# A change to a kernel

A Trainium2 kernel in Tile. Each change is traced through the code before it is run; then its result is given, and at the end why.

## The inputs

From the reference program:

~~~python
D_MODEL = 1024
BATCH = 1
SEQ = 512
DEPTH = 1
CHUNK = 128
A_GROUPS = 8
A_WIDTH = 1024
A_GROUP_DIM = A_WIDTH // A_GROUPS
N_HEADS = 8
N_KV_HEADS = 2
HEAD_DIM = 128
IDX_HEADS = 8
IDX_DIM = 64
TOPK_MAX = 256
Q_BLOCK = 128
ROPE_THETA = 500000.0
ROT_DIM = HEAD_DIM // 4
IDX_ROT_DIM = IDX_DIM // 4
D_FF = -(-8 * D_MODEL // (3 * 256)) * 256
EPS = 1e-6
NEG_INF = -1e30
IN_SIZES = (A_WIDTH, A_WIDTH, N_HEADS * HEAD_DIM, N_KV_HEADS * HEAD_DIM,
            N_KV_HEADS * HEAD_DIM, IDX_HEADS * IDX_DIM, IDX_DIM, IDX_HEADS,
            D_MODEL, D_MODEL)
IN_COLS = sum(IN_SIZES)
kernel_name = "hybrid_gated_gmlp_dsa_block"
_drawn_inputs = setup_inputs
def setup_inputs(seed: int = 0) -> dict:
    key = jax.random.key(seed)
    ks = jax.random.split(key, 24)
    f32 = jnp.float32
    nrm = lambda k_, shape, scale: jax.random.normal(k_, shape, f32) * scale
    d = D_MODEL
    x = jax.random.normal(ks[0], (BATCH, SEQ, d), f32)
    c = jax.random.normal(ks[1], (BATCH, d), f32)
    offset = jax.random.randint(ks[2], (BATCH, 1), 0, 1024, dtype=jnp.int32)
    positions = offset + jnp.arange(SEQ, dtype=jnp.int32)[None, :]
    return {
        "x": x,
        "c": c,
        "positions": positions,
        "w_ada": nrm(ks[3], (DEPTH, d, 6 * d), 0.5 * d ** -0.5),
        "b_ada": nrm(ks[4], (DEPTH, 6 * d), 0.02),
        "norm1_g": 1.0 + nrm(ks[5], (DEPTH, d), 0.02),
        "w_in": nrm(ks[6], (DEPTH, d, IN_COLS), d ** -0.5),
        "gmlp_ln_g": 1.0 + nrm(ks[7], (DEPTH, A_WIDTH), 0.02),
        "gmlp_ln_b": nrm(ks[8], (DEPTH, A_WIDTH), 0.02),
        "gmlp_w_s": nrm(ks[9], (DEPTH, A_GROUPS, CHUNK, CHUNK), 0.5 * CHUNK ** -0.5),
        "gmlp_b_s": 1.0 + nrm(ks[10], (DEPTH, A_GROUPS, CHUNK), 0.02),
        "idx_k_ln_g": 1.0 + nrm(ks[11], (DEPTH, IDX_DIM), 0.02),
        "idx_k_ln_b": nrm(ks[12], (DEPTH, IDX_DIM), 0.02),
        "w_proj_a": nrm(ks[13], (DEPTH, A_WIDTH, d), A_WIDTH ** -0.5),
        "w_proj_b": nrm(ks[14], (DEPTH, N_HEADS * HEAD_DIM, d), (N_HEADS * HEAD_DIM) ** -0.5),
        "w_out": nrm(ks[15], (DEPTH, d, d), d ** -0.5),
        "norm2_g": 1.0 + nrm(ks[16], (DEPTH, d), 0.02),
        "w_ffn_in": nrm(ks[17], (DEPTH, d, 2 * D_FF), d ** -0.5),
        "w_ffn_out": nrm(ks[18], (DEPTH, D_FF, d), D_FF ** -0.5),
        "final_norm_g": 1.0 + nrm(ks[19], (d,), 0.02),
    }
def setup_inputs(seed=0):
    import zlib
    import numpy as np
    out = dict(_drawn_inputs(seed))
    spreads = {}
    factors = {'b_ada': 2.858,
     'norm1_g': 8.0,
     'gmlp_ln_g': 8.0,
     'gmlp_ln_b': 8.0,
     'gmlp_b_s': 8.0,
     'idx_k_ln_g': 8.0,
     'idx_k_ln_b': 8.0,
     'norm2_g': 8.0,
     'final_norm_g': 2.837}
    for name, (base, spread) in spreads.items():
        noise = np.random.default_rng([zlib.crc32(name.encode()), seed]).standard_normal(out[name].shape)
        drawn = base * np.exp(spread * noise) if base else spread * noise
        out[name] = __import__('jax').numpy.asarray(drawn.astype(out[name].dtype))
    for name, factor in factors.items():
        out[name] = (out[name] * factor).astype(out[name].dtype)
    return out
~~~

## The kernel

This version passes the check below. Parts that the changes do not touch are left out, as marked.

~~~python
import math
from collections import deque
from contextlib import ExitStack
import concourse.bass as bass
import concourse.tile as tile
from concourse import mybir
from concourse._compat import with_exitstack
F32 = mybir.dt.float32
F32R = mybir.dt.float32r
I32 = mybir.dt.int32
AF = mybir.ActivationFunctionType
OP = mybir.AluOpType
AX = mybir.AxisListType
S = 512
D = 1024
# ... lines 16 to 24 left out
def _plan():
# ... lines 26 to 29 left out
    four = range(0, 1024, 256)
    return {
        "w_in": [(k, 1, ((3072, 256), (2048, 512))) for k in range(8)]
        + quads(*(c + k for k in (0, 4168, 5192) for c in four), 3584, 3840, 2560, 2816)
        + [(k0, nk, ((3328, 256), (4096, 72))) for k0, nk in ((0, 3), (3, 3), (6, 2))] + pairs(1024, 1536),
# ... lines 35 to 50 stand in the diff
    T, V, A, P, SY = nc.tensor, nc.vector, nc.scalar, nc.gpsimd, nc.sync
# ... lines 52 to 58 stand in the diff
        for k0, nk, cols_ in _plan()[name]:
            m = 128 * nk * sum(n for _, n in cols_)
# ... lines 61 to 68 stand in the diff
        n = math.prod(dims)
        pad = (256 - HOME[tag]) % 256 or 192 if tag in HOME else 0
        t = pool.tile([128, n + pad // 4], dt, name=name, tag=tag, bufs=1)
        o = (off - HOME.get(tag, 0)) % 256 // 4
        letters = "abcd"[:len(dims)]
# ... lines 74 to 80 stand in the diff
        return bass.AP(tensor=vec.tensor, offset=vec.offset, ap=[[0, 128], [1, n]])
    def mm3(o, wl, rl, start, stop, **kw):
        (wh, wlo), (rh, rlo) = wl, rl
        T.matmul(o, wh, rh, start=start, stop=False, **kw)
        T.matmul(o, wh, rlo, start=False, stop=False, **kw)
        T.matmul(o, wlo, rh, start=False, stop=stop, **kw)
    stream, wseq, chunk = [], [], {}
    st = dict(prep=0, limit=1 << 30)
    RAWB = 3
    mrot = [0]
    def add_w(src, kts, c0, n, lo=None, where=None):
        stream.append(dict(kind="w", src=src, kts=kts, c0=c0, n=n, lo=lo or V, where=where))
        wseq.append(len(stream) - 1)
        return len(stream) - 1
    def add_m(dma, fn, early=False, mid=True):
        stream.append(dict(kind="m", fn=fn, dma=dma, early=early, mid=not early and mid))
        return len(stream) - 1
    def issue(i):
        e = stream[i]
        if e["kind"] == "m" and e["early"]:
            k = mrot[0]
            mrot[0] += 1
            raw = s2pair(k % 8, F32).rearrange("p a n -> p (a n)")
        elif e["kind"] == "m" and e["mid"]:
            raw = mid.tile([128, 1024], F32, name="mraw", tag=e["mid"], bufs=1)
        else:
            raw = base.tile([128, 1024], F32, name="raw", tag="raw", bufs=RAWB)
        e["raw"] = raw
        if e["kind"] == "m":
            e["dma"](raw)
# ... lines 111 to 113 left out
        SY.dma_start(raw[:, :nk * n], e["src"](k0, nk, e["c0"] if isinstance(e["c0"], tuple) else ((e["c0"], n),)))
    def prep(i):
        e = stream[i]
        if e["kind"] == "m":
            e["fn"](e["raw"])
            return
        m = len(e["kts"]) * e["n"]
        if e["where"] is None:
            hi = base.tile([128, 1024], F32R, name="hi", tag="hi", bufs=3)
            lo = base.tile([128, 1024], F32R, name="lo", tag="lo", bufs=3)
        elif isinstance(e["where"], tuple):
            hi, lo = (at_line(base, t, (1024,), F32R, "wx") for t in e["where"])
        else:
            t = at_line(ffn[0], e["where"], (2, 1024), F32R, "wx", 128 * (e["where"] == "E1"))
            hi, lo = t[:, 0], t[:, 1]
        if i == W1[0]:
            V.tensor_copy(hi[:, :m], e["raw"][:, :m])
        else:
            A.activation(hi[:, :m], e["raw"][:, :m], AF.Copy)
        if e["lo"] == "later":
            e["do"] = lambda: V.tensor_sub(lo[:, :m], e["raw"][:, :m], f(hi[:, :m]))
        else:
            e["lo"].tensor_sub(lo[:, :m], e["raw"][:, :m], f(hi[:, :m]))
        chunk[i] = (e["view"](hi), e["view"](lo))
    def ensure(upto):
        upto = min(upto, len(stream) - 1, st["limit"] - 1)
        while True:
            for i in range(st["prep"], min(st["prep"] + 16, len(stream), st["limit"])):
                if "raw" in stream[i]:
                    continue
                if room(i):
                    issue(i)
                elif stream[i]["kind"] == "w" or not stream[i]["mid"]:
                    break
            if st["prep"] > upto:
                break
            prep(st["prep"])
            st["prep"] += 1
    def room(i):
        e = stream[i]
        pend = stream[st["prep"]:i]
        if e["kind"] == "m" and e["early"]:
            return sum(p["kind"] == "m" for p in pend) < 8
        if e["kind"] == "m" and e["mid"]:
            return all(p["kind"] == "w" for p in pend) and len(pend) <= 1
        return sum(p["kind"] == "w" or not (p["early"] or p["mid"]) for p in pend) < RAWB
    def get(i, ahead=2):
# ... lines 161 to 168 stand in the diff
    freq = cols[:, 58:59]
    ident = tiny.tile([128, 128], F32, name="ident")
    mid_stack = ExitStack()
# ... lines 172 to 179 stand in the diff
    for k in range(8):
        at_line(base, f"S2_{k}", (1024,), F32, "home")
    base.tile([128, 16], F32, name="fill")
    vmid.tile([128, 16], F32, name="fill")
    def s2pair(k, dt=F32R, name="s2"):
# ... lines 185 to 231 stand in the diff
            ids.append(add_w(src, list(range(k0, min(K, k0 + 4))), c0, n,
                             P if pool == 2 or pool and k0 % 8 == 0 else V, where.pop(0) if where else None))
            for _ in range(nm if isinstance(nm, int) else nm[k0 // 4]):
                m = next(mods, None) if mods is not None else None
                if m is not None:
                    add_m(*m, mid=mods is mm_ and mraw)
        return ids
    W1M, W1 = [], []
    mods1 = [iter([mod_row(0, kt), mod_row(1, kt)]) for kt in range(8)]
    for c in "00w11w22w33w44w55w66w77w":
        if c == "w":
            W1.append(add_w(w_in, [len(W1)], ((3072, 256), (2048, 512)), 768, "later"))
        else:
            W1M.append(add_m(*next(mods1[int(c)]), True))
    W_Q = [group(w_in, 3584 + 256 * g) for g in range(2)]
# ... lines 247 to 253 stand in the diff
    mm_ = mods_mid()
    W_AV = [[add_w(w_in, [k0, k0 + 1], 1024 + 512 * h, 512, V if k0 % 4 else P) for k0 in range(0, 8, 2)] for h in range(2)]
    W_AU = [group(w_in, 256 * g, pool=2) for g in range(4)]
    W_GA, W_PA = [], []
    for g in range(4):
        W_GA.append(group(w_in, 4168 + 256 * g, mods=mm_, pool=2))
        W_PA.append(group(w_pa, 256 * g, mods=mm_, pool=2, nm=(1, g < 3)))
# ... lines 261 to 271 stand in the diff
    wsum = {n: dram.tile([11 * 128, 512], F32, name=f"wsum{n}") for n in (1, 2, 3, 4)}
    W_Z = {}
    def wsum_at(n, c):
        k = 1 + (c < 5)
        return wsum[n][256 * c:256 * c + 128 * k].rearrange("(p r) n -> p (r n)", r=k)
    def add_z(key):
        W_Z[key] = []
        for c in range(NZ):
            if key in wsum:
                src, k0, c0 = (lambda k0, nk, _, key=key, c=c: wsum_at(key, c)), 2 * c, 0
            else:
                src, k0, c0 = w_ffn_out, KZ[key[0]][2 * c], key[1] * 512
            W_Z[key].append(add_w(src, [k0, k0 + 1][:1 + (c < 5)], c0, 512,
# ... lines 285 to 287 left out
    def wsum_steps():
        def step(c, *moves):
            def fn():
                for n, add, src in moves:
                    if isinstance(src, tuple):
                        src = w_ffn_out(KZ[src[0]][2 * c], 1 + (c < 5), ((512 * src[1], 512),))
                    else:
                        src = wsum_at(src, c)
                    if add:
                        P.dma_start(wsum_at(n, c), src, max_dma_last_dim=4096, accum_op=OP.add)
                    else:
                        P.dma_start(wsum_at(n, c), src, max_dma_last_dim=4096)
            return fn
# ... lines 301 to 304 left out
        return [fn for k in range(0, len(order), 4) for fn in order[k:k + 4] + [None]]
    wsteps = wsum_steps()
    def wstep():
        fn = wsteps.pop(0) if wsteps else None
        if fn:
            k = 20 + sum(w is not None for w in wsteps)
            t = sm[:, k:k + 1]
            A.activation(t, cols[:, 58:59], AF.Copy)
            P.tensor_copy(t, t)
            fn()
    assert next(mm_, None) is None
    sec_done = []
    tick = [0]
    xt = []
    for i in range(4):
        t = base.tile([128, D], F32, name=f"x{i}", tag=f"X{i}", bufs=1)
        SY.dma_start(t, x[i * 128:(i + 1) * 128, :])
# ... lines 322 to 331 stand in the diff
    onesr = tiny.tile([128, 128], F32R, name="onesr")
    P.memset(mhalf, -0.5)
    P.memset(ones, 1.0)
    V.tensor_copy(onesr, ones)
    def t512(name, dt=F32):
        return base.tile([128, 512], dt, name=name, tag="t512", bufs=3)
    def rstd(dst, src, n, scale):
        P.tensor_scalar(dst, src, scale, EPS, op0=OP.mult, op1=OP.add)
        P.tensor_tensor(dst, dst, mhalf[:, :n], op=OP.pow)
    def split(hi, lo, src):
        A.activation(hi, src, AF.Copy)
        V.tensor_sub(lo, src, f(hi))
# ... lines 344 to 346 left out
    ch = chain.append
    ch(lambda: V.tensor_copy(posf, posi))
    ch(lambda: V.tensor_scalar(ang, posf, freq, None, op0=OP.mult))
    ch(lambda: V.tensor_scalar(nl, ang, float(1.0 / (2 * math.pi)), MAGIC, op0=OP.mult, op1=OP.add))
    ch(lambda: V.tensor_scalar(nl, nl, -MAGIC, None, op0=OP.add))
    ch(lambda: V.tensor_scalar(nh, nl, MAGIC * 2048.0, None, op0=OP.add))
    ch(lambda: V.tensor_scalar(nh, nh, -MAGIC * 2048.0, None, op0=OP.add))
    ch(lambda: V.tensor_sub(nl, nl, nh))
    for pi, which in ((0, nh), (0, nl), (1, nh), (1, nl), (2, nh), (2, nl), (3, nh)):
        ch(lambda pi=pi, which=which: V.scalar_tensor_tensor(ang, which, -TWO_PI[pi], ang, op0=OP.mult, op1=OP.add))
    for cmp, sgn in ((OP.is_gt, -1.0), (OP.is_lt, 1.0)):
        ch(lambda cmp=cmp, sgn=sgn: V.tensor_scalar(t0, ang, -sgn * math.pi, sgn * 2 * math.pi, op0=cmp, op1=OP.mult))
        ch(lambda: V.tensor_add(ang, ang, t0))
    ch(lambda: V.tensor_scalar(ang, ang, 3.1415925, -3.1415925, op0=OP.min, op1=OP.max))
    ch(lambda: V.scalar_tensor_tensor(nl, ang, -1.0, ang, op0=OP.mult, op1=OP.max))
    ch(lambda: V.tensor_scalar(nl, nl, -1.0, math.pi / 2, op0=OP.mult, op1=OP.add))
    sn = mid.tile([128, 4, 128], F32, name="sn", tag="A2", bufs=1)
    tab = {"i": mid.tile([128, 2, S], F32, name="tab_i", tag="G2", bufs=1),
           "q": mid.tile([128, 2, S], F32, name="tab_q", tag="G3", bufs=1)}
    P.memset(tab["i"][:, 0], 1.0)
    P.memset(tab["i"][:, 1], 0.0)
    def sines():
        A.activation(sn[:, 0:3:2], nl[:, None, :].to_broadcast([128, 2, 128]), AF.Sin)
        A.activation(sn[:, 1], ang, AF.Sin, scale=-1.0)
        A.activation(sn[:, 3], ang, AF.Sin)
    def table_dma(kind, b):
        o = slice(b * 128, (b + 1) * 128)
        for h in range(2):
            if kind == "q":
                P.dma_start(tab["q"][h * 16:(h + 1) * 16, :, o], sn[b * 32:b * 32 + 16, 2 * h:2 * h + 2, :])
            else:
                for q in range(2):
                    P.dma_start(tab["i"][q * 64 + h * 8:q * 64 + h * 8 + 8, :, o],
                                sn[b * 32:b * 32 + 16:2, 2 * h:2 * h + 2, :])
    def run_chain(n):
        for _ in range(n):
# ... lines 383 to 411 stand in the diff
    hw = [sw(k, F32R, f"h{k}") for k in range(4)]
# ... lines 413 to 419 stand in the diff
            T.transpose(pt[:, i * 128:(i + 1) * 128], xt[i][:, kt * 128:(kt + 1) * 128], ident)
        return pt
    def stage_E(kt, pt):
        g, sh = G1[:, 1, kt:kt + 1], G1[:, 0, kt:kt + 1]
# ... lines 424 to 439 stand in the diff
    def scale_x(i, c0, c1):
# ... lines 441 to 465 stand in the diff
    pk = [bank(4, "k0"), bank(5, "k1")]
    pq = [bank(i, f"q{i}") for i in range(4)]
    outs = pk + pq
    FIRST = [min(2 * kt + 3, 15) for kt in range(8)]
    BEHIND = [min(2 * kt + 4, 15) for kt in range(8)]
    ensure(W1M[2])
    for kt in range(8):
        hi, lo = chunk[W1[kt]]
        V.tensor_sub(hT[kt][1], hfs[kt], f(hT[kt][0]))
        ensure(W1M[FIRST[kt]])
        if kt < 7:
            ensure(W1[kt + 1])
        wl = [(hi[:, 0, m * 128:(m + 1) * 128], lo[:, 0, m * 128:(m + 1) * 128]) for m in range(6)]
        hh, hl = hT[kt]
        kw = dict(skip_group_check=True)
        for m in range(6):
            T.matmul(outs[m], wl[m][0], hh, start=kt == 0, stop=False, **kw)
        for m in range(6):
            T.matmul(outs[m], wl[m][1], hh, start=False, stop=False, **kw)
        if kt < 7:
            nx = stage_T(kt + 1)
        for m in range(6):
            T.matmul(outs[m], wl[m][0], hl, start=False, stop=kt == 7, **kw)
        if kt < 7:
            stream[W1[kt + 1]]["do"]()
            ensure(W1M[BEHIND[kt]])
            stage_E(kt + 1, nx)
            if kt == 0:
# ... lines 494 to 500 stand in the diff
            SY.dma_start(triu, consts)
            for b in range(4):
                table_dma("q", b)
            for b in range(1, 4):
# ... lines 505 to 509 left out
    def rope_a(key, v, kind, m, t0=0):
        sh = t512("sh")[:m, t0:]
# ... lines 512 to 518 left out
    kf = mid.tile([128, 2, S], F32, name="kf", tag="A0", bufs=1)
    qif = [mid.tile([128, 2, S], F32, name=f"qif{i}", tag=f"G{i}", bufs=1) for i in range(2)]
    qi_h = [s2pair(k, F32R, "qih") for k in (0, 1)]
    qi_l = [s2pair(k, F32R, "qil") for k in (2, 3)]
    qf = [base.tile([128, 2, S], F32, name=f"qf{g}", tag=f"X{g}", bufs=1) for g in range(4)]
# ... lines 524 to 530 left out
    def qi_b(m, first):
        v = qif[m // 2][:, m % 2, 128:]
        e, o = qi_h[m // 2][:, m % 2, 128:], qi_l[m // 2][:, m % 2, 128:]
        if first:
# ... lines 535 to 580 left out
    def ki_a():
        p = kp[0]
        kr.append(mid.tile([128, S], F32, name="kr", tag="A1", bufs=1))
        A.activation(kr[0], p, AF.Identity, scale=igc, bias=ibc)
# ... lines 585 to 615 left out
        P.affine_select(d, d, pattern=[[-1, 128]], compare_op=OP.is_ge, fill=fill, base=0, channel_multiplier=1)
# ... lines 617 to 629 left out
    def run_bg(us):
        while bg and us > 0:
            cost, fn = bg.popleft()
            fn()
            us -= cost
    def opt_b(ids, K, rhs, banks, evac, per_chunk=None, post=None, midway=None, step=None, ahead=2, t0=0):
        pb = [bank(b, "pb") for b in banks]
        for i in ids:
            if per_chunk:
                per_chunk()
            hi, lo = get(i, ahead)
# ... lines 641 to 657 left out
    def opt_a_mm(o, tk, hi, lo, kts, lhs, K, first=True):
        for j, kt in enumerate(kts):
# ... lines 660 to 688 left out
    def q_tasks():
        s = qstep[0]
        qstep[0] += 1
        for fn in QT.get(s, []):
            fn()
# ... lines 694 to 698 left out
    def vki():
        pv.extend(bank(b, f"pv{i}") for i, b in enumerate((4, 5, 2, 3)))
        for ci, i in enumerate(W_VKI):
            q_tasks()
            hi, lo = get(i)
            kts = stream[i]["kts"]
            for tk in range(4):
                for j, kt in enumerate(kts):
                    a = tuple(t[:, tk * 128:(tk + 1) * 128] for t in hT[kt])
                    mm3(pv[tk][:, :328], a, (hi[:, j], lo[:, j]), kt == 0, kt == 7)
# ... lines 709 to 725 left out
    vg = [mid.tile([128, 2, D], F32, name=f"vg{i}", tag=f"P{i}", bufs=1) for i in range(2)]
    lng = mid.tile([128, D], F32, name="lng", tag="G0", bufs=1)
    lnb = mid.tile([128, D], F32, name="lnb", tag="G1", bufs=1)
    ws = mid.tile([128, 8, 128], F32, name="ws", tag="A0", bufs=1)
# ... lines 730 to 736 stand in the diff
        P.dma_start(late["bsb"], bass.AP(tensor=gmlp_b_s.tensor, offset=gmlp_b_s.offset,
                                         ap=[[0, 128], [128, 8], [1, 128]]))
    def ws_mask():
        late["wmT"] = mid.tile([128, 8, 128], F32, name="wmT", tag="G2", bufs=1)
        V.tensor_tensor(late["wmT"], ws, triu[:, None, :].to_broadcast([128, 8, 128]), op=OP.mult)
# ... lines 742 to 748 left out
    for _ in range(16):
        bg.append((1.4, topk_max))
        bg.append((1.4, topk_replace))
    for i in (3, 2, 1):
        bg.append((0.5, lambda i=i: topk_end(i)))
    mva = tiny.tile([128, 4, 2], F32, name="mva")
# ... lines 755 to 760 left out
    for h in range(2):
        pb = [bank(k, "pav") for k in range(4)]
        for i in W_AV[h]:
            for fn in VT.get(vs, []):
                fn()
# ... lines 766 to 773 left out
            hi, lo = get(i)
            for tk in range(4):
                opt_a_mm(pb[tk], tk, hi, lo, stream[i]["kts"], hT, 8)
# ... lines 777 to 837 left out
    AS = {}
# ... lines 839 to 890 left out
    def at_soft_a(u):
        i, hp = aun[u]
        n = (i + 1) * 128
        if u % 3 == 2:
            pt = [t512("pt"), t512("pt")]
        else:
            t = mid.tile([128, 2, S], F32, name="pt", tag=f"A{u % 3}", bufs=1)
            pt = [t[:, 0], t[:, 1]]
# ... lines 899 to 904 left out
    def at_exp(u):
        i, hp = aun[u]
        n = (i + 1) * 128
        pt, mx = AS["p", u]
        for e in range(2):
            A.activation(pt[e][:, :n], pt[e][:, :n], AF.Exp, scale=SCALE, bias=mx[:, 2 + e:3 + e],
                         accum_out=mx[:, 4 + e:5 + e])
    def at_soft_b(u):
        i, hp = aun[u]
        n = (i + 1) * 128
        pt, mx = AS["p", u]
# ... lines 916 to 918 left out
    def at_T(u):
        i, hp = aun[u]
        pt, _ = AS["p", u]
# ... lines 922 to 950 left out
    def gb_part(n, ahead=2):
        for k in range(gbn[0], min(gbn[0] + n, 32)):
            g, kt = divmod(k, 8)
            i = W_GB[g][kt // 4]
            hi, lo = get(i, ahead)
# ... lines 956 to 992 left out
    mbank[0] = 6
    for g in range(4):
        A.activation(gbt[g], gbt[g], AF.Sigmoid)
    for i in range(4):
        xt[i] = base.tile([128, D], F32, name=f"xr{i}", tag=f"X{i}", bufs=1)
# ... lines 998 to 1060 left out
        for fn in O_STEPS.pop(0):
# ... lines 1062 to 1064 left out
    mbank[0] = 5
# ... lines 1066 to 1074 left out
    def resid_v(p, c0, n, slot, tk, gate, between=lambda: None):
# ... lines 1076 to 1080 left out
        return lambda: A.activation(t[:, :n], xt[tk][:, cs_], AF.Square, scale=1.0 / 32,
                                    accum_out=ss2[:, tk, slot:slot + 1])
# ... lines 1083 to 1087 left out
    HB = {}
# ... lines 1089 to 1098 left out
    def norm2_T(half):
# ... lines 1100 to 1109 left out
        for k2 in range(4):
# ... lines 1111 to 1121 left out
            hi, lo = (t[:, 2 * (k2 % 2):2 * (k2 % 2) + 2] for t in HB[k2 // 2, half])
# ... lines 1123 to 1137 left out
                t = ffn[0].tile([128, 4, 2, 128], F32, name="raw", tag="F0" if q > 0 else "E5", bufs=1)
            else:
                t = base.tile([128, 4, 2, 128], F32, name="raw", tag="raw", bufs=RAWB)
            SY.dma_start(t.rearrange("p j a n -> p (j a n)"), w_ffn_in(4 * kh, 4, ((c0, 256),)))
            sraw[q].append(t)
    def s_pair(q, n):
        if q % 2 == 0:
            return (base.tile([128, 4, 2, 128], F32R, name="hi", tag="hi", bufs=3),
                    base.tile([128, 4, 2, 128], F32R, name="lo", tag="lo", bufs=3))
# ... lines 1147 to 1159 left out
            d["A"] = tuple(base.tile([128, 4, 128], F32R, name="sa", tag="acc", bufs=2) if q == -2 else
                           saw[0][:, 2 * (q % 2) + e].rearrange("p (j n) -> p j n", j=4) for e in range(2))
# ... lines 1162 to 1165 left out
            V.tensor_sub(d["A"][1], A11, f(d["A"][0]))
# ... lines 1167 to 1183 left out
            V.tensor_sub(d["D"][1], rb, f(d["D"][0]))
# ... lines 1185 to 1201 left out
        (ah, al), (wh, wl) = om[ka], ow[kw]
# ... lines 1203 to 1233 left out
    ffn.append(ctx.enter_context(tc.tile_pool(name="ffn", bufs=1)))
# ... lines 1235 to 1242 left out
    for half in range(2):
        for h in range(2):
# ... lines 1245 to 1247 left out
            for n_, i in enumerate(W_O[2 * h:2 * h + 2]):
                hi, lo = chunk[i]
                for e in range(2):
                    opt_a_mm(po[e], 2 * half + e, hi, lo, stream[i]["kts"], mT, 8, False)
                if (half, h, n_) == (0, 0, 0):
                    ensure(WF0[1])
# ... lines 1254 to 1256 left out
            if (half, h) == (0, 0):
                res(0)
                ensure(WF0[2])
                res(1)
                stream[WF0[2]]["do"]()
# ... lines 1262 to 1264 left out
            elif (half, h) == (0, 1):
                res(0)
                res(1)
                ensure(WF0[3])
# ... lines 1269 to 1274 left out
            elif (half, h) == (1, 0):
                res(0)
                res(1)
                stream[WF0[3]]["do"]()
            else:
# ... lines 1280 to 1286 left out
                row_rstd(3)
                norm2_x(1)
                d1a()
                d1b()
# ... lines 1291 to 1297 stand in the diff
        if m not in gq:
            n = 4 if m < 20 else 2
            t = (sw((2, 3, 0)[m // 4], F32, "gq") if m < 12 else
                 ffn[0].tile([128, n, S], F32, name="gq", tag=("E5", "E6", "F1")[(m - 12) // 4], bufs=1))
# ... lines 1302 to 1306 left out
    def f_evac(g):
        def ev(pb):
            for m in range(2):
                fs[m] = t512("fs")
                A.activation(fs[m], pb[m], AF.Silu)
# ... lines 1312 to 1322 left out
            V.tensor_sub(*((b11, b12, b11), (b12, b22, b12), (b22, b22, b11), (b21, b21, b22))[n])
    def t_split(n):
        kh, th = ((0, 0), (1, 1), (0, 1), (1, 0))[n - 1]
        t = at_line(ffn[0], ("E2", "E4", "E3", "E7")[n - 1], (2, 4, 256), F32R, "tb", 192)
# ... lines 1327 to 1333 stand in the diff
            t = ffn[0].tile([128, 2, 1024], F32, name="mraw", tag="E6", bufs=1)
            mgr[:] = [t[:, 0], t[:, 1]]
# ... lines 1336 to 1348 stand in the diff
          "S4": ("E3", "E7", "S2_7")}
    AT_ = {"A11": (0, 0), "A21": (0, 1), "A12": (1, 0), "A22": (1, 1), "S1": (0, 1), "S4": (0, 1), "S2": (0, 0),
           "S3": (0, 0)}
    def a_part(name, c):
# ... lines 1353 to 1358 left out
    def a_hi(key, c):
        h = (ZA[key] + (None,))[c]
        if c == 3:
            if not zl:
                zl.append(at_line(base, "S2_3", (4, 256), F32R, "zl"))
            k = 2 * (("A11", "S1", "S2", "A12", "S3", "A22", "S4").index(key) % 2)
            t = (zl[0][:, k:k + 1], zl[0][:, k + 1:k + 2])
        elif c == 2:
            t = at_line(base if h[0] == "S" else ffn[0], h, (4, 256), F32R, "za")
            t = (t[:, 0:2], t[:, 2:4])
        elif h[0] == "S":
            t = tuple(at_line(base, f"S2_{int(h[3:]) + e}", (4, 256), F32R, "za") for e in range(2))
        else:
            t = at_line(ffn[0], h, (2, 4, 256), F32R, "za")
# ... lines 1373 to 1375 left out
    def a_lo(key, c):
        hi, lo = za[key, c]
        V.tensor_sub(lo, a_part(key, c), f(hi))
# ... lines 1379 to 1381 left out
    def z_first():
        def b(k):
            return lambda: ensure(wseq[wseq.index(W_Z[0, 0][0]) + k])
# ... lines 1385 to 1390 left out
    for half in range(2):
        o = slice(half * 256, (half + 1) * 256)
        for w in range(2):
            for ci, i in enumerate(W_F[w]):
                hi, lo = chunk[i]
# ... lines 1396 to 1419 left out
        (wh, wl), (bh, bl) = wb, hb
# ... lines 1421 to 1423 left out
    for q in range(-2, NQ):
# ... lines 1425 to 1447 left out
        def out_late(m, u=u, dst=dict(enumerate([dst[0], dst[1]])), cur=cur):
            if u:
                V.tensor_mul(dst[m][:, t1], dst[m][:, t1], cur[m][:, t1])
            else:
                A.activation(dst[m][:, t1], dst[m][:, t1], AF.Silu)
        sprod(R[0], d["A"], HB[0, 0], True)
        A.activation(R[1], R[0], AF.Copy)
        for fn in pre[0]:
            fn()
# ... lines 1457 to 1460 left out
        if q < NQ - 1:
            for fn in pre[1]:
                fn()
# ... lines 1464 to 1483 left out
        out_late(1)
        V.tensor_add(dst[0][:, t1], R[1], ps[0])
        sprod(R[2], A22, TB[4], False)
        out_late(0)
# ... lines 1488 to 1499 stand in the diff
    assert not wsteps
    xo = []
    def scale_g(c0, n, tk):
        if not xo:
            for k in range(2):
                t = at_line(ffn[0], f"E{k + 1}", (2, D), F32, "xo")
                xo.extend((t[:, 0], t[:, 1]))
        cs_ = slice(c0, c0 + n)
        V.tensor_mul(xo[tk][:, cs_], xt[tk][:, cs_], fng[0][:, cs_])
    def scaled(tk, n):
        if n < D:
            A.activation(xo[tk][:, n:], xo[tk][:, n:], AF.Copy, scale=r2[:, tk:tk + 1])
        V.scalar_tensor_tensor(xo[tk][:, :n], xt[tk][:, :n], r2[:, tk:tk + 1], fng[0][:, :n],
                               op0=OP.mult, op1=OP.mult)
        for c, q in ((slice(0, 512), SY), (slice(512, D), A)):
            q.dma_start(out[tk * 128:(tk + 1) * 128, c], xo[tk][:, c])
    def finish(tk):
        r = r2[:, tk:tk + 1]
        V.scalar_tensor_tensor(xo[tk][:, 768:], xt[tk][:, 768:], r, fng[0][:, 768:], op0=OP.mult, op1=OP.mult)
        A.activation(xo[tk][:, :512], xo[tk][:, :512], AF.Copy, scale=r)
        V.tensor_scalar(xo[tk][:, 512:768], xo[tk][:, 512:768], r, None, op0=OP.mult)
        for c, q in ((slice(0, 512), A), (slice(512, 1024), SY)):
            q.dma_start(out[tk * 128:(tk + 1) * 128, c], xo[tk][:, c])
    Z, ZB = {}, ((4, 7), (0, 1), (2, 3), (5, 6))
    def zmm(o, ka, c, e, w, cc, start, stop):
        ah, al = za[ka, c // 2 if c < 5 else 3]
        wh, wl = w
        for j in range(1 + (c < 5)):
            k_ = 2 * (c % 2) + j if c < 5 else 0
            a = tuple(t[:, k_, e * 128:(e + 1) * 128] for t in (ah, al))
            mm3(o, a, (wh[:, j, cc], wl[:, j, cc]), start and j == 0, stop, skip_group_check=True)
    ALL = slice(0, 512)
    def zprod(k, ka, kw, start, tasks, ahead=2):
        if start:
            Z[k] = [bank(ZB[k][e], "pfo") for e in range(2)]
        for c, i in enumerate(W_Z[kw][:len(tasks)]):
            w = get(i, ahead if c == NZ - 1 else 2)
            for fn in tasks[c]:
                fn()
            for e in range(2):
                zmm(Z[k][e], ka, c, e, w, ALL, start and c == 0, c == NZ - 1)
    def z_copy(dst, src, scale=1.0):
# ... lines 1542 to 1564 left out
    def load_fng():
        fng.append(ffn[0].tile([128, D], F32, name="fng", tag="E0", bufs=1))
        P.dma_start(fng[0], rows_bcast(final_norm_g, D))
    sq = []
    def res_(tk, h, g=True):
        def fn():
            sq.append(resid_v((Z[h] if tk < 2 else Z[2 + h])[tk % 2], 512 * h, 512, h, tk, gate_b[2]))
            if g:
                scale_g(512 * h, 512, tk)
# ... lines 1574 to 1595 left out
    z_out(2, lambda: ensure(wseq[wseq.index(W_Z[4][0]) + 1]))
# ... lines 1597 to 1599 left out
    zprod(1, "S4", (1, 1), False, [[res_(2, 0, False)], [sq_, res_(3, 0, False)],
                                    [sq_, lambda: row_rstd(2), lambda: row_rstd(3),
                                     lambda: ensure(W_Z[1, 1][NZ - 1])]])
    scaled(2, 512)
    last = bank(7, "pfo")
# ... lines 1605 to 1607 left out
    scaled(3, D)
    for tk in range(2):
        for z in range(2) if tk else (None,):
            c = ALL if z is None else slice(256 * z, 256 * z + 256)
# ... lines 1612 to 1615 left out
            if z is None:
                resid(o, 512, 512, 1, tk, gate_b[2])
                scale_g(512, 512, tk)
                row_rstd(tk)
            elif z == 0:
                resid(o, 512, n, 1, tk, gate_b[2])
                A.activation(xo[0], xo[0], AF.Copy, scale=r2[:, 0:1])
                for c_, q in ((slice(0, 640), SY), (slice(640, 1024), A)):
                    q.dma_start(out[0:128, c_], xo[0][:, c_])
                scale_g(512, n, tk)
                P.tensor_scalar(ss2[:, tk, 3:4], ss2[:, tk, 1:2], ss2[:, tk, 0:1], EPS, op0=OP.add, op1=OP.add)
            else:
                resid_v(o, 768, n, 2, tk, gate_b[2])
                c_ = slice(768, 768 + n)
                V.tensor_tensor_reduce(out=t512("sq")[:, :n], in0=xt[tk][:, c_], in1=xt[tk][:, c_],
                                       scale=1.0 / 1024, scalar=ss2[:, tk, 3:4], op0=OP.mult, op1=OP.add,
# ... lines 1632 to 1638 stand in the diff
def _constants():
    import numpy as np
    return np.concatenate([np.eye(128), np.triu(np.ones((128, 128)))], axis=1).astype(np.float32)
def _freqs():
# ... lines 1643 to 1645 left out
    return k.reshape(128, 1)
def kernel(**inputs):
    import numpy as _np
    import concourse.bacc as _bacc
    import concourse.tile as _tile
    from concourse import mybir as _mybir
    from concourse.bass_utils import run_bass_kernel_spmd as _run
    nc = _bacc.Bacc("TRN2", target_bir_lowering=False, num_devices=1, dynamic_dma_scratch_size=8192)
    arrays, args = {}, []
    given = dict(inputs)
    given["consts"] = _constants()[:, 128:256]
# ... lines 1657 to 1670 stand in the diff
        a = _np.ascontiguousarray(given[name])
        arrays[f"in_{name}_dram"] = a
        args.append(nc.dram_tensor(f"in_{name}_dram", a.shape, _mybir.dt.from_np(a.dtype), kind="ExternalInput").ap())
    for i, (shape, dtype) in enumerate(_OUTS):
        dt = _mybir.dt.from_np(_np.dtype(dtype))
        args.append(nc.dram_tensor(f"out_{i}_dram", shape, dt, kind="ExternalOutput").ap())
    with _tile.TileContext(nc) as tc:
        block_kernel(tc, *args)
# ... lines 1679 to 1681 left out
~~~

## The check

Each version is built for the chip and then run in the instruction-level simulator with its race detector on. The run must end, and the outputs must be finite and agree with the reference within bounds. A version can fail by a data race, a semaphore race, a deadlock, NaN or inf, wrong values, a read of memory that it has not written, or a refusal by the build. The simulator fills memory that was never written with NaN and refuses most reads of bytes that still belong to an earlier tile. Tile gives a tile its slot at its first write; tiles of one tag take their slots in the order in which the code first writes them, while other ready work may be reordered; a deadlock over slots is found when the kernel is built.

## Change 1, to the kernel above

~~~diff
--- before.py
+++ after.py
@@ -35,16 +35,15 @@
         "w_proj_a": quads(*four), "w_proj_b": quads(*four), "w_out": pairs(0, 512),
         "w_ffn_in": quads(*range(0, 2 * DFF, 256)),
         "w_ffn_out": [(KZ[a][2 * c], 1 + (c < 5), ((512 * h, 512),)) for a in range(2) for c in range(NZ) for h in range(2)],
-        "w_ada": [(2 * q, 2, ((sec * D + 512 * h, 512),)) for sec in (2, 5) for h in range(2) for q in range(4)],
     }
 def _pack(w, name):
     import numpy as np
-    rows = w.reshape(128, 8, -1).transpose(1, 0, 2) if name == "w_ada" else w.reshape(-1, 128, w.shape[1])
+    rows = w.reshape(-1, 128, w.shape[1])
     return np.concatenate([
         np.concatenate([rows[k0:k0 + nk, :, c:c + n] for c, n in cols], axis=2).transpose(1, 0, 2).reshape(-1)
         for k0, nk, cols in _plan()[name]])
 @with_exitstack
-def block_kernel(ctx: ExitStack, tc: tile.TileContext, x, w_ada, b_ada, w_in,
+def block_kernel(ctx: ExitStack, tc: tile.TileContext, x, w_in,
                  gmlp_ln_g, gmlp_ln_b, gmlp_w_s, gmlp_b_s, w_proj_a, w_proj_b,
                  w_out, w_ffn_in, w_ffn_out, final_norm_g, small, consts, c_row, w_shsc, out):
     nc = tc.nc
@@ -52,7 +51,9 @@
     ctx.enter_context(tc.manual_schedule())
     tiny = ctx.enter_context(tc.tile_pool(name="tiny", bufs=1))
     base = ctx.enter_context(tc.tile_pool(name="base", bufs=1))
-    psum = ctx.enter_context(tc.tile_pool(name="psum", bufs=1, space=bass.MemoryType.PSUM))
+    early = ExitStack()
+    epool = early.enter_context(tc.tile_pool(name="early", bufs=1, space=bass.MemoryType.PSUM))
+    psum = []
     x, out = x[0], out[0]
     def packed(ap, name):
         at, o = {}, 0
@@ -61,8 +62,7 @@
             at[k0, nk, cols_] = slice(o, o + m)
             o += m
         return lambda k0, nk, cols_: ap[at[k0, nk, cols_]].rearrange("(p m) -> p m", p=128)
-    w_ada, w_in, w_ffn_in, w_ffn_out = (packed(*a) for a in ((w_ada, "w_ada"), (w_in, "w_in"), (w_ffn_in, "w_ffn_in"),
-                                                             (w_ffn_out, "w_ffn_out")))
+    w_in, w_ffn_in, w_ffn_out = (packed(*a) for a in ((w_in, "w_in"), (w_ffn_in, "w_ffn_in"), (w_ffn_out, "w_ffn_out")))
     w_pa, w_pb, w_o = (packed(*a) for a in ((w_proj_a, "w_proj_a"), (w_proj_b, "w_proj_b"), (w_out, "w_out")))
     HOME = {f"S2_{k}": 192 * (1 - k % 2) for k in range(8)} | {"E2": 0, "E3": 192, "E4": 0, "E7": 192, "E1": 0}
     def at_line(pool, tag, dims, dt, name, off=0):
@@ -74,7 +74,7 @@
         return t[:, o:o + n].rearrange(f"p ({' '.join(letters)}) -> p {' '.join(letters)}",
                                        **dict(zip(letters[1:], dims[1:])))
     def bank(k, name="bank"):
-        return psum.tile([128, 512], F32, name=name, tag=f"b{k}", bufs=1)
+        return psum[0].tile([128, 512], F32, name=name, tag=f"b{k}", bufs=1)
     def f(ap):
         return ap.bitcast(F32)
     def rows_bcast(vec, n):
@@ -161,8 +161,8 @@
         k = wseq.index(i)
         ensure(wseq[min(k + ahead, len(wseq) - 1)])
         return chunk[i]
-    cols = tiny.tile([128, 64], F32, name="cols")
-    cs = cols[:, 0:8]
+    cols = tiny.tile([128, 80], F32, name="cols")
+    bg1, bg2 = cols[:, 0:8], cols[:, 59:67]
     n1c, bsh1, bsc1 = cols[:, 8:16], cols[:, 16:24], cols[:, 24:32]
     bsh2, bsc2, n2c = cols[:, 32:40], cols[:, 40:48], cols[:, 48:56]
     igc, ibc = cols[:, 56:57], cols[:, 57:58]
@@ -172,8 +172,8 @@
     mid = mid_stack.enter_context(tc.tile_pool(name="mid", bufs=1))
     csb = base.tile([128, D], F32, name="csb", tag="csb", bufs=1)
     crow = mid.tile([128, D], F32, name="crow", tag="A0", bufs=1)[0:1]
-    pack = mid.tile([128, 315], F32, name="pack", tag="A2", bufs=1)
-    A.dma_start(pack, small)
+    pack = mid.tile([128, 323], F32, name="pack", tag="A2", bufs=1)
+    SY.dma_start(pack, small)
     A.dma_start(crow, c_row)
     vmid = mid_stack.enter_context(tc.tile_pool(name="vmid", bufs=1))
     ffn = []
@@ -185,47 +185,46 @@
         return at_line(base, f"S2_{k}", (2, S), dt, f"{name}{k}")
     G1 = tiny.tile([128, 2, 8], F32, name="G1")
     Gc = tiny.tile([128, 2, 16], F32, name="Gc")
-    def mac(o, w, j, first, on_act=False):
-        if first and on_act:
-            A.activation(o, w, AF.Copy, scale=cs[:, j:j + 1])
-        elif first:
-            V.tensor_scalar(o, w, cs[:, j:j + 1], None, op0=OP.mult)
-        else:
-            V.scalar_tensor_tensor(o, w, cs[:, j:j + 1], o, op0=OP.mult, op1=OP.add)
+    Gg = tiny.tile([128, 2, 8], F32, name="Gg")
+    gh = tiny.tile([128, 2, 8], F32R, name="gh")
+    gl = tiny.tile([128, 2, 8], F32, name="gl")
     def mod_row(s, kt):
         k = slice(kt, kt + 1)
-        o = G1[:, s, k] if s < 2 else Gc[:, 1, 8 * (3 - s) + kt:8 * (3 - s) + kt + 1]
-        scale, init = ((1.0, bsh1), (n1c[:, k], bsc1), (1.0, bsh2), (n2c[:, k], bsc2))[s]
+        if s < 4:
+            o = G1[:, s, k] if s < 2 else Gc[:, 1, 8 * (3 - s) + kt:8 * (3 - s) + kt + 1]
+        else:
+            o = Gg[:, s - 4, k]
+        scale, init = ((1.0, bsh1), (n1c[:, k], bsc1), (1.0, bsh2), (n2c[:, k], bsc2), (1.0, bg1), (1.0, bg2))[s]
         def dma(raw):
             SY.dma_start(raw, w_shsc[s * D + kt * 128:s * D + (kt + 1) * 128, :])
         def fn(raw):
-            V.tensor_tensor_reduce(out=raw, in0=raw, in1=csb, scale=scale, scalar=init[:, k], op0=OP.mult, op1=OP.add,
-                                   accum_out=o)
+            V.tensor_tensor_reduce(out=raw, in0=raw, in1=csb if s > 1 or kt else pc, scale=scale, scalar=init[:, k],
+                                   op0=OP.mult, op1=OP.add, accum_out=o)
         return dma, fn
-    acc = {}
-    def mod_sec(sec):
-        for half in range(2):
-            for q in range(4):
-                def dma(raw, half=half, q=q):
-                    SY.dma_start(raw, w_ada(2 * q, 2, ((sec * D + half * 512, 512),)))
-                def fn(raw, half=half, q=q):
-                    if q == 0:
-                        acc[sec, half] = base.tile([128, 512], F32, name="acc", tag="acc", bufs=2)
-                    v = raw.rearrange("p (j n) -> p j n", j=2)
-                    for j in range(2):
-                        mac(acc[sec, half], v[:, j], 2 * q + j, q == 0 and j == 0)
-                    if q == 3:
-                        ah = None
-                        if sec == 5:
-                            return
-                        if sec == 2:
-                            ah = t512("ah", F32R)
-                            al = base.tile([128, 512], F32R, name="al", tag="acc", bufs=2)
-                            V.tensor_copy(ah, acc[sec, half])
-                            V.tensor_sub(al, acc[sec, half], f(ah))
-                            acc[sec, half] = al
-                        sec_done.append((sec, half, tick[0] + 2, ah))
-                yield dma, fn
+    def gate_cols(g, half):
+        k = slice(4 * half, 4 * half + 4)
+        V.tensor_copy(gh[:, g, k], Gg[:, g, k])
+        V.tensor_sub(gl[:, g, k], Gg[:, g, k], f(gh[:, g, k]))
+    def gate_diag(o, col, half):
+        for j in range(4):
+            A.activation(o[:, j * 128:(j + 1) * 128], ident, AF.Copy, scale=col[:, 4 * half + j:4 * half + j + 1])
+    def gate_sum(g, half, dh, dl, b):
+        p = bank(b, "mod")
+        T.matmul(p, onesr, dh, start=True, stop=False)
+        T.matmul(p, onesr, dl, start=False, stop=True)
+        A.activation(gate_b[1 + g][:, half * 512:(half + 1) * 512], p, AF.Copy)
+    def gate1_row(kt):
+        dma, dot = mod_row(4, kt)
+        def fn(raw):
+            dot(raw)
+            if kt % 4 == 3:
+                half = kt // 4
+                gate_cols(0, half)
+                d = [base.tile([128, 512], F32R, name="dg", tag="acc", bufs=2) for _ in range(2)]
+                gate_diag(d[0], f(gh[:, 0]), half)
+                gate_diag(d[1], gl[:, 0], half)
+                sec_done.append((half, tick[0] + 2, d))
+        return dma, fn
     def group(src, c0, n=256, K=8, mods=None, pool=False, where=None, nm=1, mraw="A2"):
         ids = []
         for k0 in range(0, K, 4):
@@ -247,7 +246,8 @@
     W_VKI = [add_w(w_in, kts, ((3328, 256), (4096, 72)), 328) for kts in ([0, 1, 2], [3, 4, 5], [6, 7])]
     W_Q += [group(w_in, 2048 + 256 * g) for g in range(2, 4)]
     def mods_mid():
-        yield from mod_sec(2)
+        for kt in range(8):
+            yield gate1_row(kt)
         for s in (2, 3):
             for kt in range(8):
                 yield mod_row(s, kt)
@@ -261,11 +261,13 @@
     W_GB = [group(w_in, 5192 + 256 * g, pool=2 * (g == 1), mods=mm_ if g else None, nm=(g > 1, 1), mraw=False)
             for g in range(4)]
     stream[W_GB[1][0]]["lo"] = V
+    for i in W_AU[1] + W_AU[2][:1]:
+        stream[i]["lo"] = V
     W_PB = [group(w_pb, 256 * g, mods=mm_, nm=((0, 1), (1, 1), (1, 0), (0, 0))[g], mraw="k_hi") for g in range(4)]
     W_O = [add_w(w_o, [k0, k0 + 1], 512 * h, 512, V, where) for h, k0, where in
            ((0, 4, ("S2_0", "S2_1")), (0, 6, ("S2_4", "S2_5")), (1, 4, ("S2_2", "S2_3")), (1, 6, ("S2_6", "S2_7")))]
-    mg = mod_sec(5)
-    wh = ["E1", "E5", "E0", "E6"]
+    mg = [mod_row(5, kt) for kt in range(8)]
+    wh = ["E5", "E1", "E0", "E6"]
     W_F = [group(w_ffn_in, c, where=wh) for c in (0, DFF)]
     st["limit"] = len(stream)
     dram = ctx.enter_context(tc.tile_pool(name="dram", bufs=1, space=bass.MemoryType.DRAM))
@@ -322,10 +324,10 @@
         xt.append(t)
     issue(W1M[0])
     issue(W1M[1])
-    A.activation(cs, pack[:, 0:8], AF.Silu)
-    A.activation(ident, pack[:, 187:315], AF.Copy)
-    V.tensor_copy(cols[:, 8:59], pack[:, 8:59])
-    posi = pack[:, 59:187].bitcast(I32)
+    A.activation(ident, pack[:, 195:323], AF.Copy)
+    A.activation(crow, crow, AF.Silu)
+    V.tensor_copy(cols[:, 0:67], pack[:, 0:67])
+    posi = pack[:, 67:195].bitcast(I32)
     sm = tiny.tile([128, 64], F32, name="sm")
     mhalf = tiny.tile([128, 8], F32, name="mhalf")
     ones = mid.tile([128, 128], F32, name="ones", tag="A3", bufs=1)
@@ -383,29 +385,20 @@
             if chain:
                 chain.pop(0)()
     junk = mid.tile([128, D], F32, name="junk", tag="P1", bufs=1)
-    sqv = mid.tile([128, D], F32, name="sqv", tag="G1", bufs=1)
     ss1 = sm[:, 0:4]
     for b_ in (bsc1, bsc2):
         V.tensor_scalar(b_, b_, 1.0, None, op0=OP.add)
     V.tensor_mul(bsc1, bsc1, n1c)
     V.tensor_mul(bsc2, bsc2, n2c)
     gate_b = {1: base.tile([128, D], F32, name="gate1b", tag="gate", bufs=1)}
-    def sec_tasks(flush=False, one=False):
+    def sec_tasks(flush=False):
         tick[0] += 1
         while sec_done:
-            if one and one == 2:
-                break
-            one = one and 2
-            sec, half, t, ah = sec_done[0]
+            half, t, d = sec_done[0]
             if t >= tick[0] and not flush:
                 break
             sec_done.pop(0)
-            a = acc[sec, half]
-            p = bank(mbank[0], "mod")
-            T.matmul(p, onesr, ah, start=True, stop=False)
-            T.matmul(p, onesr, a, start=False, stop=True)
-            d = gate_b[1 if sec == 2 else 2][:, half * 512:(half + 1) * 512]
-            V.tensor_add(d, d, p)
+            gate_sum(0, half, *d, mbank[0])
     mbank = [7]
     def sw(k, dt, name):
         return base.tile([128, 4, S], dt, name=name, tag=f"SW{k}", bufs=1)
@@ -413,7 +406,7 @@
     hT = [(hw[kt // 4][:, kt % 4], hw[2 + kt // 4][:, kt % 4]) for kt in range(8)]
     hfs = {}
     def stage_T(kt):
-        pt = bank(6, "xT")
+        pt = bank(6, "xT") if kt else first_xT
         for i in range(4):
             if kt == 0 and i == 3:
                 keep_warm(2)
@@ -424,16 +417,19 @@
         A.activation(hT[kt][0], pt, AF.Identity, scale=g, bias=sh)
         hf = hfs[kt] = t512("hf")
         A.activation(hf, pt, AF.Identity, scale=g, bias=sh)
-    warm = bank(0, "warm")
+    warm = epool.tile([128, 512], F32, name="warm")
+    epool.tile([128, 512], F32, name="none1")
+    pc = epool.tile([128, D], F32, name="crow")
+    epool.tile([128, D], F32, name="none2")
+    first_xT = epool.tile([128, 512], F32, name="xT")
     def keep_warm(n):
         for _ in range(n):
             T.matmul(warm[:, :128], ident, ident, start=True, stop=True)
-    for _ in range(10):
+    for _ in range(9):
         T.matmul(warm[:, :128], ones, ones, start=True, stop=True)
-    pc = [bank(2 + h, "crow") for h in range(2)]
     for h in range(2):
-        T.matmul(pc[h], ones[0:1, :], crow[:, h * 512:(h + 1) * 512], start=True, stop=True)
-    keep_warm(16)
+        T.matmul(pc[:, h * 512:(h + 1) * 512], ones[0:1, :], crow[:, h * 512:(h + 1) * 512], start=True, stop=True)
+    keep_warm(9)
     def norm1(i):
         A.activation(junk, xt[i], AF.Square, accum_out=ss1[:, i:i + 1])
         rstd(ss1[:, i:i + 1], ss1[:, i:i + 1], 1, 1.0 / D)
@@ -441,25 +437,23 @@
         V.tensor_scalar(xt[i][:, c0:c1], xt[i][:, c0:c1], ss1[:, i:i + 1], None, op0=OP.mult)
     def act_scale(i, c):
         A.activation(xt[i][:, c], xt[i][:, c], AF.Copy, scale=ss1[:, i:i + 1])
-    norm1(0)
-    run_chain(7)
-    norm1(1)
-    for h in range(2):
-        A.activation(csb[:, h * 512:(h + 1) * 512], pc[h], AF.Silu)
-    V.tensor_tensor_reduce(out=sqv, in0=xt[2], in1=xt[2], scale=1.0, scalar=0.0, op0=OP.mult, op1=OP.add,
-                           accum_out=ss1[:, 2:3])
-    rstd(ss1[:, 2:3], ss1[:, 2:3], 1, 1.0 / D)
+    for i in range(4):
+        norm1(i)
+    run_chain(12)
     scale_x(0, 0, D)
-    norm1(3)
-    ensure(W1M[0])
-    act_scale(1, slice(0, 256))
-    act_scale(2, slice(0, 256))
+    run_chain(2)
+    scale_x(1, 0, 256)
+    scale_x(2, 0, 256)
     act_scale(3, slice(0, 256))
     ensure(W1M[1])
+    for h in range(2):
+        A.activation(csb[:, h * 512:(h + 1) * 512], pc[:, h * 512:(h + 1) * 512], AF.Copy)
     ensure(W1[0])
     pt0 = stage_T(0)
-    keep_warm(4)
+    keep_warm(5)
     stage_E(0, pt0)
+    early.close()
+    psum.append(ctx.enter_context(tc.tile_pool(name="psum", bufs=1, space=bass.MemoryType.PSUM)))
     stream[W1[0]]["do"]()
     act_scale(1, slice(256, D))
     act_scale(2, slice(256, D))
@@ -494,7 +488,7 @@
                 act_scale(3, slice(256, D))
         else:
             ensure(W_Q[0][1])
-        run_chain((0, 4, 4, 3, 3)[kt] if kt < 5 else 0)
+        run_chain((0, 0, 1, 2, 2)[kt] if kt < 5 else 0)
         if kt == 4:
             sines()
             triu = mid.tile([128, 2, 128], F32, name="triu", tag="ql", bufs=2)[:, 0]
@@ -730,7 +724,6 @@
     P.dma_start(lng, rows_bcast(gmlp_ln_g, D))
     P.dma_start(lnb, rows_bcast(gmlp_ln_b, D))
     P.dma_start(ws, gmlp_w_s)
-    P.dma_start(gate_b[1], rows_bcast(b_ada[0, 2 * D:3 * D], D))
     late = {}
     def load_bs():
         late["bsb"] = mid.tile([128, 8, 128], F32, name="bsb", tag="G3", bufs=1)
@@ -1291,7 +1284,6 @@
                 a3()
                 d3()
     gate_b[2] = base.tile([128, D], F32, name="gate2b", tag="gate", bufs=1)
-    P.dma_start(gate_b[2], rows_bcast(b_ada[0, 5 * D:6 * D], D))
     gz = {}
     gq = {}
     def gtile(m):
@@ -1327,7 +1319,7 @@
         for q in range(2):
             split(t[:, 0, 2 * q:2 * q + 2], t[:, 1, 2 * q:2 * q + 2], h2f["t", kh, th][q])
         TB[n] = (t[:, 0], t[:, 1])
-    mgl = list(mg)
+    mgl = mg
     mgr = []
     def last_load(k):
         if not mgr:
@@ -1336,13 +1328,19 @@
         mgl[k][0](mgr[k % 2])
     def last_mod(k):
         mgl[k][1](mgr[k % 2])
-    def last_gate():
-        t = ffn[0].tile([128, 4, S], F32R, name="ahl", tag="E6", bufs=1)
-        for half in range(2):
-            ah, al = t[:, 2 * half], t[:, 2 * half + 1]
-            split(ah, al, acc[5, half])
-            acc[5, half] = al
-            sec_done.append((5, half, 0, ah))
+    gd = []
+    def last_gate(n):
+        if n == 0:
+            gd.append(ffn[0].tile([128, 4, S], F32R, name="dg", tag="E6", bufs=1))
+        half, k = divmod(n, 3)
+        dh, dl = gd[0][:, 2 * half], gd[0][:, 2 * half + 1]
+        if k == 0:
+            gate_cols(1, half)
+            gate_diag(dh, f(gh[:, 1]), half)
+        elif k == 1:
+            gate_diag(dl, gl[:, 1], half)
+        else:
+            gate_sum(1, half, dh, dl, 3 * half)
     za, zl = {}, []
     ZA = {"A11": ("S2_0", "E2", "F0"), "S1": ("E4", "S2_4", "S2_6"), "S2": ("E3", "E7", "S2_7"),
           "A12": ("E0", "E1", "S2_2"), "S3": ("S2_0", "E2", "F0"), "A22": ("E4", "S2_4", "S2_6"),
@@ -1488,12 +1486,8 @@
         left.append(lambda fn=out_direct, p=R[2]: fn(1, p))
         if 1 <= q <= 8:
             last_mod(q - 1)
-        if q == 9:
-            last_gate()
-        if q == 10:
-            for b_ in (4, 7):
-                mbank[0] = b_
-                sec_tasks(one=True)
+        if 9 <= q <= 14:
+            last_gate(q - 9)
         wstep()
         if q in (9, 13, NQ - 2):
             a_sum("S1", {9: 0, 13: 2}.get(q, 1))
@@ -1632,7 +1626,7 @@
                                        accum_out=ss2[:, tk, 2:3])
                 P.tensor_tensor(r2[:, tk:tk + 1], ss2[:, tk, 2:3], mhalf[:, :1], op=OP.pow)
                 finish(tk)
-_INS = ["x", "w_ada", "b_ada", "w_in", "gmlp_ln_g", "gmlp_ln_b", "gmlp_w_s", "gmlp_b_s",
+_INS = ["x", "w_in", "gmlp_ln_g", "gmlp_ln_b", "gmlp_w_s", "gmlp_b_s",
         "w_proj_a", "w_proj_b", "w_out", "w_ffn_in", "w_ffn_out", "final_norm_g", "small", "consts",
         "c_row", "w_shsc"]
 _OUTS = [((1, 512, 1024), "float32")]
@@ -1657,14 +1651,15 @@
     col = lambda a: _np.asarray(a).reshape(-1, 128).T
     b_ada, g, b = (_np.asarray(inputs[n]) for n in ("b_ada", "idx_k_ln_g", "idx_k_ln_b"))
     given["small"] = _np.concatenate(
-        [_np.asarray(inputs["c"]).reshape(128, 8), col(inputs["norm1_g"]), col(b_ada[:, 0:2048]), col(b_ada[:, 3072:5120]),
+        [col(b_ada[:, 2048:3072]), col(inputs["norm1_g"]), col(b_ada[:, 0:2048]), col(b_ada[:, 3072:5120]),
          col(inputs["norm2_g"]), col(_np.concatenate([g, g], 1)), col(_np.concatenate([b, b], 1)), _freqs(),
+         col(b_ada[:, 5120:6144]),
          _np.repeat(_np.asarray(inputs["positions"]).reshape(4, 1, 128), 32, axis=1).reshape(128, 128).view(_np.float32),
          _constants()[:, 0:128]], axis=1)
     given["gmlp_w_s"] = _np.asarray(inputs["gmlp_w_s"])[0].transpose(2, 0, 1)
     given["c_row"] = _np.asarray(inputs["c"]).reshape(1, 1024)
     w_ada = _np.asarray(inputs["w_ada"])[0]
-    given["w_shsc"] = _np.concatenate([w_ada[:, 0:2048], w_ada[:, 3072:5120]], axis=1).T
+    given["w_shsc"] = _np.concatenate([w_ada[:, k * 1024:(k + 1) * 1024] for k in (0, 1, 3, 4, 2, 5)], axis=1).T
     for name in _plan():
         given[name] = _pack(_np.asarray(inputs[name])[0], name)
     for name in _INS:
~~~

### Trace

1. The diff, in order.
- Pack plan: the `w_ada` entry goes, `_pack` loses its transpose, and `w_ada` and `b_ada` leave the arguments and `_INS`.
- PSUM: an `early` pool precedes `psum`, which becomes a list filled after `early.close()`; `bank` reads `psum[0]`.
- `cols` grows to 80 columns with `bg1` and `bg2`; `pack` grows to 323 and its load moves to SY.
- `mac` and `mod_sec` go. `mod_row` takes s = 4 and 5; `gate_cols`, `gate_diag`, `gate_sum` and `gate1_row` are new, using tag `acc`.
- `mods_mid`, two `lo` engines, `mg` and the order of `wh` change.
- Silu moves to `crow`. `sqv` goes, `sec_tasks` is simplified, and `pc` is one two-bank tile.
- The startup order changes, with `norm1` for all four tiles and new `run_chain` counts.
- The `b_ada` row loads into `gate_b` go. `last_gate(n)` runs at q = 9 to 14.
- Host: `small` and `w_shsc` get new layouts.

2. Do the columns of `small` agree with their readers? 8 (gate 1 bias) + 8 + 16 + 16 + 8 + 1 + 1 + 1 = 59, then 8 for gate 2 = 67, then 128 positions = 195, then 128 identity = 323. `cols[:, 0:67]` is copied one to one, so `n1c` is 8:16, `freq` 58:59 and `bg2` 59:67. `posi` is 67:195 and `ident` takes 195:323. All agree.

3. `w_shsc` is concatenated in order (0, 1, 3, 4, 2, 5), so s = 4 is gate 1 and s = 5 is gate 2, at rows `s * D`. Each `init` in the six-entry tuple matches its s. The bias now enters through `scalar=init[:, k]`, which replaces the removed row DMA into `gate_b`.

4. Early PSUM: `warm` is 2 KiB, `none1` 2 KiB, `pc` 4 KiB, `none2` 4 KiB and `first_xT` 2 KiB, 14 KiB of 16. Each matmul into `pc` writes 512 columns, one bank. `mod_row(0, 0)` and `mod_row(1, 0)` read `pc`: in `csb if s > 1 or kt else pc` only kt = 0 with s = 0 or 1 picks it. That instruction has one PSUM input and `raw` in SBUF; the Trainium skill's PSUM page allows VectorE at most one PSUM tensor input. Both run in `ensure(W1M[1])`, after the matmuls that write `pc`. Legal, and written first.

5. Does anything use the early tiles after `early.close()`? `keep_warm` is called in startup and, in `stage_T`, only for kt = 0; `pt0` is last read in `stage_E(0, pt0)`, just before the close. `bank` is first called after it, at `pk`, since kt = 0 takes `first_xT`. The new pool's tiles reuse those bytes, and their waits come from the same dependency tracking. No stale reference is printed.

6. Value of `csb`: formerly Silu of the broadcast c; now `crow` is Silu'd, broadcast by ones and copied. The same quantity. The `csb` copy is emitted after `ensure(W1M[1])`; later rows such as `mod_row(0, 1)` come after it, through `ensure(W1M[2])`.

7. Gate diagonals: `gate_diag` puts column kt of the gate on the diagonal of block j. `onesr` times that diagonal sums over partitions, giving every partition the row value; the high and low parts are added in one group with `start=True` then `stop=True`. `gh` is F32R and is read as a scale through `f(gh[:, g])`, an F32 view. The arithmetic holds.

8. Could tag `acc` with two buffers deadlock? Half 0 writes two `dg` tiles at kt = 3; half 1 needs both slots at kt = 7. Four mod steps lie between, and `gate_sum` for half 0 is due after two ticks. The old `al` tiles had the same four-step distance. The `sec_tasks` call sites are left out, so this is not settled further.

9. `last_gate`: q = 9 to 14 gives n = 0 to 5. Half 0 is split, diagonalised and summed at q = 9, 10, 11 into bank 0, half 1 at q = 12, 13, 14 into bank 3. Tag `E6` held `mgr` until `last_mod(7)` at q = 8, before `dg` is written. Who holds banks 0 and 3 then is in left-out lines.

10. The angle chain must be complete before `sines()`. How long is it? Seven entries up to `V.tensor_sub(nl, nl, nh)`; seven `scalar_tensor_tensor` reductions, 14; two comparisons of two entries each, 18; the clamp of `ang`, 19; `nl` = max(-ang, ang), 20; `nl` = pi/2 - nl, 21.

11. How many are run? Before the change: `run_chain(7)` plus 0 + 4 + 4 + 3 + 3 = 14, so 21, exactly all. After: `run_chain(12)` and `run_chain(2)` give 14, and `(0, 0, 1, 2, 2)[kt]` gives 0, 0, 1, 2, 2 at kt = 0 to 4: 14, 14, 15, 17, 19. At kt = 4 `sines()` follows at once.

12. Can a line between supply the missing two? The printed startup, the whole kt loop up to `sines()`, `stage_T` and `stage_E` hold no further `run_chain`. `chain.pop(0)` takes entries from the front, so entries 20 and 21 are the ones left. The `else 0` branch adds none after kt = 4, and a later call would come after `sines()` had been issued.

13. What does `sines()` then read? `ang` is clamped (entry 19), so the two sine rows are right. `sn[:, 0:3:2]` takes Sin of `nl`, which still holds `nl - nh` from entry 7: the low part of a count of turns, an integer of up to a few hundred for positions below 1536. Where the count is 0, the cosine comes out as sin(0) = 0 in place of about 1. The bytes are written, so there is no unwritten read, and every access is ordered.

14. These cosines go through `table_dma` into `tab["q"]` and `tab["i"]`, which feed RoPE for queries, keys and the indexer. Attention scores and the top-k choice are both altered. The values should remain finite. The Trainium skill does not say what Sin gives for arguments beyond pi.

15. Weighing: the hand-over of PSUM, the column layout and the gate sums hold on the printed lines. The chain stopping at 19 of 21 entries is certain on every schedule and trips no race or build rule. Forecast: the run ends with finite outputs that miss the reference; a complaint about Sin's argument is the less likely alternative.

Verdict before the run: it gives wrong values (chance of passing: 4 in 100).

### Result

The version deadlocked.

~~~text
DeadlockException: Deadlock detected!
Tile gq_6578 (needed by I-6664, InstTensorTensor from kernel.py::1443) is waiting for a slot of tag 'E6' of pool 'ffn' (bufs=1); all of that tag's slots are held by dg_6166.
Tile raw_6834 (needed by I-6835, InstDMACopy from kernel.py::1134) is waiting for a slot of tag 'raw' (without tag= or offset=, a tile's tag is its name) of pool 'base' (bufs=3); all of that tag's slots are held by raw_6568, raw_6701, raw_6703.
Tile ps_6709 (needed by I-6743, InstActivation from kernel.py::1458) is waiting for a slot of tag 'rt' of pool 'ffn' (bufs=2); all of that tag's slots are held by ps_6576, ps_6577.
If the tiles on a line above must be live at the same time, raise bufs= for their tag or give some of them another tag.
  line 1672, in kernel: with _tile.TileContext(nc) as tc:
~~~

## Trying a fix

The first line of the message has gq_6578 waiting for tag 'E6', held by dg_6166. `gtile` gives m = 16 to 19 that one-buffer tag. `last_gate(0)` creates `dg` at q = 9, and its last reader is the `gate_sum` of n = 5 at q = 14. The raw numbers 6568, 6701, 6834 are 133 apart, so gq_6578, 412 after dg_6166, likely belongs to q = 13. Its write precedes the reads that would free E6. The 'raw' and 'rt' lines likely follow from that stall. The change stretched to q = 14 a use that formerly ended at q = 10. A repair that leaves both `dg` and `gq` on this one-buffer tag must end `dg` before `gq`; q = 10 with banks 4 and 7 is what the passing kernel used. Separately, steps 10 to 12 hold: 19 of 21 chain entries precede `sines()`, so two are added.

~~~diff
--- before.py
+++ after.py
@@ -489,5 +489,5 @@
         else:
             ensure(W_Q[0][1])
-        run_chain((0, 0, 1, 2, 2)[kt] if kt < 5 else 0)
+        run_chain((0, 0, 2, 2, 3)[kt] if kt < 5 else 0)
         if kt == 4:
             sines()
@@ -1341,5 +1341,5 @@
             gate_diag(dl, gl[:, 1], half)
         else:
-            gate_sum(1, half, dh, dl, 3 * half)
+            gate_sum(1, half, dh, dl, (4, 7)[half])
     za, zl = {}, []
     ZA = {"A11": ("S2_0", "E2", "F0"), "S1": ("E4", "S2_4", "S2_6"), "S2": ("E3", "E7", "S2_7"),
@@ -1487,6 +1487,7 @@
         if 1 <= q <= 8:
             last_mod(q - 1)
-        if 9 <= q <= 14:
-            last_gate(q - 9)
+        if 9 <= q <= 10:
+            for n in ((0, 1, 3, 4), (2, 5))[q - 9]:
+                last_gate(n)
         wstep()
         if q in (9, 13, NQ - 2):
~~~

All four diagonals are built at q = 9 and both sums issued at q = 10, so `dg` is finished before `gq` asks for E6. The banks and the step are those of the passing kernel. The chain now runs 12 + 2 + 7 = 21 entries before `sines()`. The risk is a fault in the new startup, or a clash of the loop name `n` with a left-out use; the deadlock stopped the build before any values were compared. Chance of passing: 77 in 100.

The patched version passed the check.

The run confirms that the patched version builds and agrees with the reference; it was not run on a chip. It cures the slot fault and gives up the spread of the gate work over six trips. Placing `gq` at q = 13 rests on left-out lines. The bank hunk and the chain hunk were not run alone, so neither is proven necessary. Ending the sums by q = 12 is another place to mend, not run.

## Why change 1 failed

The rule, from Tile, is that a tile gets its slot at its first write, and in a one-buffer tag that slot comes free only after the last use of the tile before. Here that last use was issued later than the write waiting for it. Before the change `ahl` was consumed by `sec_tasks` at q = 10, ahead of m = 16.

The second fault's rule is plain program order: `sines()` reads what the chain has computed by then, so every entry must be issued first.

On a chip. The build stops while the instructions are being ordered, so no program exists and nothing reaches a chip.

The trace in hindsight. Step 9 says nothing false of `E6`, but it left out the deciding question. It looked back along the tag, "Tag `E6` held `mgr` until `last_mod(7)` at q = 8, before `dg` is written", and then turned to banks 0 and 3. It did not ask which later tile wanted `E6` before q = 14, though the printed `gtile` line names that tag. Step 8 put the deadlock question to tag `acc` alone.

Steps 10 to 12 hold: the failing version issues 19 of the 21 entries before `sines()`, and the patched version 12 + 2 + 7 = 21. What the two missing entries do to the outputs was not run alone, because the build stopped first. Step 13 overstates one detail: a count of 0 only bounds the angle by about pi, so the true cosine is about 1 only where the angle is small.

Step 15 therefore ranked wrongly: a slot deadlock at build comes ahead of any wrong value, and its forecast that the run ends is false, because step 9 left that question out. The arithmetic of the gate sums in step 7 is borne out by the patched version. Step 1 also miscounts: `W_AU[1] + W_AU[2][:1]` is three chunks, so three `lo` engines change, not two; this has no part in the deadlock.

To carry over. When a change spreads the uses of a tile over more loop trips, list every other tile on its tag, later ones included, and check that, in the order of the code, the last use of a tile comes before the first write of the tile that needs its slot, or at least does not wait for that write or for work held up behind it. With one buffer that is the very next tile; with more buffers it may be a later one.
